# A change to a kernel

A Trainium2 kernel in Tile for eight cores. Each change is traced through the code before it is run; then its result is given, and at the end why.

## The inputs

From the reference program:

~~~python
D_MODEL = 1024
BATCH = 1
SEQ = 256
DEPTH = 2
N_HEADS = 16
HEAD_DIM = D_MODEL // N_HEADS
N_MIXERS = 2
DILATED_GROUPS = ((128, 1), (512, 4), (2048, 16))
N_DIL_GROUPS = len(DILATED_GROUPS)
N_KV_HEADS = 4
Q_PER_KV = N_HEADS // N_KV_HEADS
Q_BLOCK = 128
GRID_W = 64
ROPE_THETA = 10000.0
D_FF = (7 * D_MODEL) // 2
N_EXPERTS = 8
TOP_K = 2
N_MOD = 6
EPS = 1e-6
NEG_INF = -1e30
kernel_name = 'hybrid_dilated_axial_moe_encoder'
_drawn_inputs = setup_float32
def setup_float32(seed: int = 0) -> dict:
    key = jax.random.key(0)
    ks = jax.random.split(key, 18)
    f32 = jnp.float32
    D = D_MODEL
    def nrm(k, shape, fan_in):
        return jax.random.normal(k, shape, f32) * (fan_in ** -0.5)
    return {
        'x': jax.random.normal(ks[0], (BATCH, SEQ, D), f32),
        'c': jax.random.normal(ks[1], (BATCH, D), f32),
        'mod_w': nrm(ks[2], (DEPTH, D, N_MOD * D), D),
        'mod_b': 0.02 * jax.random.normal(ks[3], (DEPTH, N_MOD * D), f32),
        'norm_g': 1.0 + 0.02 * jax.random.normal(ks[4], (DEPTH, 4, D), f32),
        'l0_w_in': nrm(ks[5], (D, N_DIL_GROUPS * 3 * D), D),
        'l0_w_out': nrm(ks[6], (D, D), D),
        'l0_ffn_w_gate': nrm(ks[7], (D, D_FF), D),
        'l0_ffn_w_up': nrm(ks[8], (D, D_FF), D),
        'l0_ffn_w_down': nrm(ks[9], (D_FF, D), D_FF),
        'l1_w_in': nrm(ks[10], (D, D + 2 * N_KV_HEADS * HEAD_DIM), D),
        'l1_q_norm_g': 1.0 + 0.02 * jax.random.normal(ks[11], (HEAD_DIM,), f32),
        'l1_k_norm_g': 1.0 + 0.02 * jax.random.normal(ks[12], (HEAD_DIM,), f32),
        'l1_w_out': nrm(ks[13], (D, D), D),
        'l1_router_w': nrm(ks[14], (D, N_EXPERTS), D),
        'l1_exp_w_gate': nrm(ks[15], (N_EXPERTS, D, D_FF), D),
        'l1_exp_w_up': nrm(ks[16], (N_EXPERTS, D, D_FF), D),
        'l1_exp_w_down': nrm(ks[17], (N_EXPERTS, D_FF, D), D_FF),
    }
def setup_float32(seed=0):
    import zlib
    import numpy as np
    out = dict(_drawn_inputs(seed))
    spreads = {}
    factors = {'l1_q_norm_g': 3.654, 'l1_k_norm_g': 3.653}
    for name, (base, spread) in spreads.items():
        noise = np.random.default_rng([zlib.crc32(name.encode()), seed]).standard_normal(out[name].shape)
        drawn = base * np.exp(spread * noise) if base else spread * noise
        out[name] = __import__('jax').numpy.asarray(drawn.astype(out[name].dtype))
    for name, factor in factors.items():
        out[name] = (out[name] * factor).astype(out[name].dtype)
    return out
def setup_inputs():
    return {k: jnp.asarray(v).astype(jnp.bfloat16) for k, v in setup_float32(0).items()}
~~~

## The kernel

This version passes the check below. Parts that the changes do not touch are left out, as marked.

~~~python
import numpy as np
import concourse.bass as bass
from concourse import mybir
from concourse.dve_ops import TENSOR_MUL_SAT
F32, F16, BF = mybir.dt.float32, mybir.dt.float16, mybir.dt.bfloat16
AF = mybir.ActivationFunctionType
ALU = mybir.AluOpType
AX = mybir.AxisListType
RG = [list(range(8))]
D, T, DFF, FS = 1024, 256, 3584, 448
EPS = 1e-6
PERM = np.array([2 * (p % 128) + p // 128 for p in range(256)])
def input_shard_spec():
    ax = ("core_a", "core_b", "hbm")
    return {
        "l0_ffn_w_gate": (None, ax),
        "l0_ffn_w_up": (None, ax),
        "l0_ffn_w_down": (ax, None),
        "l1_exp_w_gate": (None, None, ax),
        "l1_exp_w_up": (None, None, ax),
        "l1_exp_w_down": (None, ax, None),
    }
# ... lines 23 to 25 left out
    ident = np.eye(128, dtype=np.float16)
# ... lines 27 to 45 left out
    half = 16
    freqs = (10000.0 ** (-np.arange(half, dtype=np.float64) / half))
    cs = np.zeros((128, 2, 256), np.float32)
# ... lines 49 to 53 left out
        cs[p, 0], cs[p, 1] = np.cos(ang), np.sin(ang)
# ... lines 55 to 58 left out
    tri = np.zeros((128, 640), np.float16)
# ... lines 60 to 62 left out
def kernel(tc, ins, outs):
    nc = tc.nc
    ident_d, dist_d, nsl_d, sel_d, cs_d, rot_d, tri_d = [
        nc.inline_tensor(a, name=n) for a, n in zip(_tables(), ("ident", "dist", "nsl", "sel", "cs", "rot", "tri"))
# ... lines 67 to 71 left out
    def act(**kw):
        i = nc.scalar.activation(**kw)
        if table["load"] is not None:
            tc.add_manual_dep(i.ins, table["load"].ins.name, order_dep, reason="table")
        table["last"] = i
        return i
    def use_table(name):
        i = nc.scalar.preload_act_table_set(name)
        if table["last"] is not None:
            tc.add_manual_dep(i.ins, table["last"].ins.name, order_dep, reason="table")
        table["load"] = i
    def after(i, j):
        tc.add_manual_dep(i.ins, j.ins.name, order_dep, reason="order")
        return i
    def gated(i, j):
        tc.add_manual_dep(i.ins, j.ins.name, sync_dep, reason="gate")
        return i
    wq, plan, depth = [], [], [4]
    def wdma(out, in_, gate=None):
        i = nc.sync.dma_start(out=out, in_=in_)
        if len(wq) >= depth[0]:
            tc.add_manual_dep(i.ins, wq[-depth[0]].ins.name, sync_dep, reason="pace")
        if gate is not None:
            tc.add_manual_dep(i.ins, gate.ins.name, sync_dep, reason="gate")
        wq.append(i)
        return i
    def emit(n, gate=None):
        while n and plan:
            n -= 1
            p = plan.pop(0)
            if callable(p):
                p = p()
                plan[0:0] = p[1:]
                p = p[0]
            wdma(*p, gate=gate)
# ... lines 107 to 114 left out
    ):
        def pa(shape, dt=F32):
            return psa.tile(shape, dt, name="pa", tag="pa")
        def pb(shape, dt=F32):
            return psb.tile(shape, dt, name="pb", tag="pb")
        def exchange(out, in_, pattern, gather):
            with tc.collective(replica_groups=RG, shared_outs=[out], sems=1) as cc:
                (recv,) = cc.sems
                kw = {"repeat": pattern} if gather else {"rearrange": pattern}
                inc = cc.remote_dma_broadcast_einops(out, in_, remote_sem=recv, **kw)
                cc.wait_inc(recv, inc, acquire=[out])
        use_table("natural_log_exp_and_others")
        rowsA = cst.tile([128, 128], BF, name="rowsA")
        rowsB = cst.tile([128, 128], BF, name="rowsB")
        ident = cst.tile([128, 128], F16, name="ident_s")
# ... lines 130 to 133 left out
        modw0 = wts.tile([128, 8, 256], BF, name="modw0", tag="w")
        wdma(modw0[:], ins["mod_w"][0].rearrange("(k p) n -> p k n", p=128)[:, :, bass.ds(pid * 256, 256)])
        early = wts.tile([128, 9216], BF, name="early", tag="w")
# ... lines 137 to 144 left out
        nsl = cst.tile([128, 2], F32, name="nsl_s")
        sel = cst.tile([128, 2, 32], BF, name="sel_s")
        win = wts.tile([128, 9, 8, 128], BF, name="win", tag="w")
        wv = ins["l0_w_in"].rearrange("(k p) n -> p k n", p=128)
        wdma(win[:, 0], wv[:, :, bass.ds(pid * 128, 128)])
        rem = cst.tile([128, 4, 1024], BF, name="rem")
        big = cst.tile([128, 6144], BF, name="big")
        onesb = cst.tile([128, 128], BF, name="onesb")
        nc.vector.memset(onesb[:], 1.0)
        blk1 = cst.tile([128, 128], BF, name="blk1")
# ... lines 155 to 157 left out
        epst = cst.tile([128, 1], F32, name="epst")
        nc.vector.memset(epst[:], EPS)
        eps64 = cst.tile([128, 1], F32, name="eps64")
        nc.vector.memset(eps64[:], 64 * EPS)
        zero = cst.tile([128, 128], BF, name="zero")
        nc.gpsimd.memset(zero[:], 0.0)
        ones16 = cst.tile([128, 128], F16, name="ones16")
        nc.vector.memset(ones16[:], 1.0)
        identb = cst.tile([128, 128], BF, name="identb")
        nc.vector.tensor_copy(identb[:], ident[:])
        made = {}
        vA = cst.tile([128, 104], F32, name="vA")
        p = pa([128, 104])
        nc.tensor.matmul(p[:, 96:104], lhsT=rowsA[96:104, :], rhs=ident[96:104, 96:104], start=True, stop=True)
        cT = cst.tile([128, 8], F32, name="cT")
        nc.vector.tensor_copy(cT[:], p[:, 96:104])
        cact = cst.tile([128, 8], F16, name="cact")
        ex = wrk.tile([128, 8], F32, name="ex")
# ... lines 176 to 179 left out
        def modmm(w, nb, name):
            ps = pa([128, nb])
            for b in range(nb):
                for k in range(8):
                    made["mm"] = nc.tensor.matmul(ps[:, b:b + 1], lhsT=w[:, k, b * 128:(b + 1) * 128],
                                                  rhs=cact[:, k:k + 1], start=(k == 0), stop=(k == 7))
                    if "op" in made:
                        after(made["mm"], made["op"])
            loc = cst.tile([128, nb], F32, name=name + "l")
            made["m"] = nc.vector.tensor_copy(loc[:], ps[:])
            return loc[:]
        def modall(nb, name):
            return cst.tile([128, 8, nb], F32, name=name)
# ... lines 193 to 204 left out
        vB = cst.tile([128, 64], F32, name="vB")
# ... lines 206 to 209 left out
        cs = cst.tile([128, 2, 256], F16, name="cs_s")
        rot = cst.tile([128, 128], F16, name="rot_s")
        tri = cst.tile([128, 640], F16, name="tri_s")
        iota = tri[:, 128:640]
        rw = cst.tile([128, 8, 8], BF, name="rw")
        rowsC = cst.tile([2, 128], BF, name="rowsC")
        def addmb(src, nb, off, name):
            out = cst.tile([128, nb], F32, name=name)
            nc.vector.tensor_tensor(out=out[:], in0=src[:].rearrange("p r b -> p (r b)"), in1=vA[:, off:off + nb],
                                    op=ALU.add)
            return out
        def scale1(sc, g, name):
            out = cst.tile([128, 8], F32, name=name)
            made[name] = nc.vector.scalar_tensor_tensor(out=out[:], in0=sc, scalar=1.0, in1=g, op0=ALU.add, op1=ALU.mult)
            return out
        def prod(a, b, name):
            out = cst.tile([128, 8], F32, name=name)
            nc.vector.tensor_tensor(out=out[:], in0=a, in1=b, op=ALU.mult)
            return out
# ... lines 229 to 231 left out
        ps = pb([128, 512])
        for _ in range(6):
            after(nc.tensor.matmul(ps[:], lhsT=zero[:], rhs=modw0[:, 0:2].rearrange("p k n -> p (k n)"), start=True,
                                   stop=True), made["mm"])
        xT = cst.tile([128, 8, 32], F32, name="xT")
        diag = cst.tile([128, 2, 128], F16, name="diag")
        for q in range(2):
            junk = wrk.tile([128, 1024], BF, name="junk", tag="ms")
            ssq = wrk.tile([128, 1], F32, name="ssq")
# ... lines 241 to 268 left out
        tc.add_manual_dep(i.ins, made["A1"].ins.name, sync_dep, reason="after the first exchange")
        qk = cst.tile([128, 2, 3, 256], F16, name="qk")
# ... lines 271 to 280 left out
        W = {}
        def wo_rows(l):
            return ins[f"l{l}_w_out"][bass.ds(pid * 128, 128)]
        def plan_modw1():
            t = wts.tile([128, 5120], BF, name="modw1", tag="w")
            W["modw1"] = m = t[:, 0:4096].rearrange("p (k n) -> p k n", k=8)
            W["wo0"] = wo = t[:, 4096:5120]
            return [(m[:, 2 * j:2 * j + 2], mwv[0, :, 2 * j:2 * j + 2, bass.ds(pid * 512 + 2048, 512)])
                    for j in range(4)] + [(wo, wo_rows(0))]
        def plan_mid():
            t = wts.tile([128, 9216], BF, name="mid", tag="w")
# ... lines 292 to 302 left out
        def plan_ffn(g, u, d, name, rems):
            def f():
                t = wts.tile([128, 10240], BF, name=name, tag="w")
# ... lines 306 to 319 left out
        def plan_expert(e):
            dd = ins["l1_exp_w_down"]
            return plan_ffn(ins["l1_exp_w_gate"][e], ins["l1_exp_w_up"][e], dd[e], f"e{e}",
                            [(dd[e + i], e // 2, i) for i in range(2)] if e % 2 == 0 else [])
        def plan_moe():
            W["moe"] = wts.tile([128, 10240], BF, name="moe", tag="w")
            return plan_expert(5)()
# ... lines 327 to 339 left out
        def expsum(src, neg, P, scale):
            den = wrk4.tile([128, 1], F32, name="den")
            act(out=P, in_=src, func=AF.Exp, scale=scale, bias=neg, accum_out=den[:])
            return den
        def pv(Ps, dens, O, vs):
            tps, pts = [], []
            for (q, h, hs, qs), P, den in zip(units, Ps, dens):
                n = len(vs(h, q))
                dg = wrk4.tile([128, 128], F16, name="dg")
# ... lines 349 to 356 left out
                for tp in tps[-2:]:
                    pt = wrk4.tile([128, n, 128], F16, name="pt")
# ... lines 359 to 369 left out
        for q, h, hs, qs in units:
            S = pa([128, 512])
# ... lines 372 to 376 left out
        for (q, h, hs, qs), S in zip(units, Ss):
            ms = wrk.tile([128, 512], F32, name="ms", tag="ms")
            neg = wrk4.tile([128, 1], F32, name="neg")
            nc.vector.tensor_tensor_reduce(out=ms[:], in0=S[:], in1=bias[:, h, q], scale=-1.0, scalar=3.0e38,
                                           op0=ALU.add, op1=ALU.min, accum_out=neg[:])
            P = wrk4.tile([128, 512], F16, name="P")
            dens.append(expsum(ms[:], neg[:], P[:], -1.0))
            Ps.append(P)
        vt = cst.tile([128, 2, 3, 128], F16, name="vt")
# ... lines 386 to 393 left out
        O = pb([128, 256])
        hsl = lambda h: slice(64 * h, 64 * h + 64)
        pv(Ps, dens, O, lambda h, q: [vt[:, 0, 0, hsl(h)], vt[:, 1, 0, hsl(h)], vt[:, q, 1, hsl(h)], vt[:, q, 2, hsl(h)]])
        oT = cst.tile([128, 256], F16, name="oT0", tag="oT")
        made["oT"] = nc.vector.tensor_copy(oT[:], O[:])
        GG = [[None] * 2, [None] * 2]
        AA = [[None] * 2, [None] * 2]
        BB = [[None] * 2, [None] * 2]
        m2 = modall(4, "m2a")
        def mod0():
            mv = addmb(m2, 32, 16, "mv2")
            GG[0][0] = prod(mv[:, 0:8], ng(0, 1), "GG00")
            BB[0][1] = mv[:, 8:16]
            AA[0][1] = scale1(mv[:, 16:24], ng(0, 2), "AA01")
            GG[0][1] = prod(mv[:, 24:32], ng(0, 3), "GG01")
        def bck(v):
            return v.unsqueeze(2).broadcast_to([128, 8, 32])
        def bct(v):
            return v.unsqueeze(1).broadcast_to([128, 8, 32])
        def rstd(src, between=None):
            sq = wrk.tile([128, 8, 32], BF, name="sq")
            act(out=sq[:], in_=src, func=AF.Square)
            if between is not None:
                between()
            ss = pb([128, 32])
            for m in range(8):
                nc.tensor.matmul(ss[:], lhsT=onesb[:], rhs=sq[:, m], start=(m == 0), stop=(m == 7))
            rs = wrk.tile([128, 32], F32, name="rs")
            act(out=rs[:], in_=ss[:], func=AF.Ln, scale=1.0 / D, bias=epst[:])
            act(out=rs[:], in_=rs[:], func=AF.Exp, scale=-0.5)
            return rs
        def residual(yps, gg, out=None):
            t = wrk.tile([128, 8, 32], F32, name="rt", tag="rt")
            rs = rstd(yps, lambda: nc.vector.tensor_tensor(out=t[:], in0=yps, in1=bck(gg), op=ALU.mult))
            nc.vector.tensor_tensor(out=t[:], in0=t[:], in1=bct(rs[:]), op=ALU.mult)
            nc.vector.tensor_tensor(out=xT[:] if out is None else out, in0=xT[:], in1=t[:], op=ALU.add)
        def modulated(a, b, name):
            u = wrk.tile([128, 8, 32], F32, name="u", tag="u")
            nc.vector.tensor_tensor(out=u[:], in0=xT[:], in1=bck(a), op=ALU.mult)
            rs = rstd(xT[:])
            nc.vector.tensor_tensor(out=u[:], in0=u[:], in1=bct(rs[:]), op=ALU.mult)
            h = cst.tile([128, 8, 32], F16, name=name + "l")
            made["h"] = nc.vector.tensor_tensor(out=h[:], in0=u[:], in1=bck(b), op=ALU.add)
            return h
        Hv = big[:, 0:2048].bitcast(F16).rearrange("p (r k t) -> p r k t", r=8, k=8)
        def modulate_gather(a, b, name):
            h = modulated(a, b, name)
            exchange(Hv, h[:], "R p k t -> S p R k t", True)
            return Hv
        def reduce_scatter(make, halves=False, extra=None):
            yb = big[:, 2048:4096].bitcast(F16).rearrange("p (x s m t) -> p x s m t", x=2, s=8, m=4)
            yr = big[:, 4096:6144].bitcast(F16).rearrange("p (x r f) -> p x r f", x=2, r=8)
            with tc.collective(replica_groups=RG, shared_outs=[yr[:, 0], yr[:, 1]] + ([extra[0][:]] if extra else []),
                               sems=3) as cc:
                for x in range(2):
                    for i in range(2):
                        ps = make(2 * x + i)
                        for j in range(2):
                            src, dst = ps[:, j], yb[:, x, :, 2 * i + j, :]
                            if halves:
                                src = src.rearrange("p (h s t) -> p s h t", h=2, s=8)
                                dst = dst.rearrange("p s (h t) -> p s h t", h=2)
                            else:
                                src = src.rearrange("p (s t) -> p s t", s=8)
                            made["y"] = (nc.scalar.copy if j else nc.vector.tensor_copy)(dst, src)
                    inc = cc.remote_dma_broadcast_einops(yr[:, x], yb[:, x].rearrange("p s m t -> p s (m t)"),
                                                         remote_sem=cc.sems[x], rearrange="R p S f -> S p R f")
                if extra is not None:
                    cc.remote_dma_broadcast_einops(extra[0][:], extra[1](), remote_sem=cc.sems[2],
                                                   repeat="R p b -> S p R b")
                for x in range(2):
                    cc.wait_inc(cc.sems[x], inc, acquire=[yr[:, x]])
                if extra is not None:
                    cc.wait_inc(cc.sems[2], inc, acquire=[extra[0][:]])
            if extra is not None:
                extra[2]()
            y = pa([128, 8, 32])
            for x in range(2):
                for r in range(8):
                    nc.tensor.matmul(y[:, 4 * x:4 * x + 4].rearrange("p m t -> p (m t)"), lhsT=ident[:], rhs=yr[:, x, r],
                                     start=(r == 0), stop=(r == 7))
            return y
        def outproj(oT, wo, extra=None):
            def make(i):
                ps = pb([128, 2, 256])
                for j in range(2):
                    m = 2 * i + j
                    made["op"] = nc.tensor.matmul(ps[:, j], lhsT=wo[:, m * 128:(m + 1) * 128], rhs=oT[:], start=True,
                                                  stop=True)
                return ps
            return reduce_scatter(make, extra=extra)
        def warm(n):
            ps = pb([128, 512])
            for _ in range(n):
                nc.tensor.matmul(ps[:], lhsT=zero[:], rhs=iota.bitcast(BF), start=True, stop=True)
        y = outproj(oT, W["wo0"], (m2, lambda: modmm(W["modw1"], 4, "m2"), mod0))
        ps = pb([128, 8, 32])
        for k in range(8):
            for q in range(2):
# ... lines 493 to 497 left out
        H = modulate_gather(AA[0][1][:], BB[0][1], "H0")
        emit(21, made["h"])
        warm(10)
        use_table("silu_and_others")
        def gate_up(gu, rhs, at, half, s, bank, pe=None, ac=None, ve=None):
            pe = pe or (lambda a: a.rearrange("p (r t) -> p r t", r=8))
            ac = ac or (lambda a: a)
            ch = {}
            def chunk(i, c):
                if i % 2 == 0:
                    ch["bank"] = bank(i // 2)
                ch[c] = ch["bank"][:, i % 2]
                for k in range(8):
                    nc.tensor.matmul(pe(ch[c]), lhsT=gu[:, k, c * 128:(c + 1) * 128], rhs=rhs(k),
                                     start=(k == 0), stop=(k == 7))
            def silu(c):
                pn = 128 if c < 3 else 64
                act(out=ac(s[0:pn, c]), in_=ac(ch[c][0:pn]), func=AF.Silu)
            def mult(f0):
                c, lo = f0 // 128, f0 % 128
                u, ul = 3 + (f0 + 64) // 128, (f0 + 64) % 128
                ol = 64 * half if c == 3 else lo
                o, a, b = at[ol:ol + 64, c], s[lo:lo + 64, c], ch[u][ul:ul + 64]
                if ve is None:
                    nc.vector.tensor_tensor(out=o, in0=a, in1=b, op=ALU.mult)
                else:
                    nc.vector.custom_op(TENSOR_MUL_SAT, out=ve(o), in0=ve(a), in1=ve(b), s0=3.0e38, s1=-3.0e38)
            chunk(0, 3)
            chunk(1, 0)
            silu(0)
            silu(3)
            chunk(2, 4)
            chunk(3, 1)
            silu(1)
            mult(0)
            mult(64)
            mult(128)
            chunk(4, 5)
            chunk(5, 2)
            silu(2)
            mult(192)
            mult(256)
            chunk(6, 6)
            mult(320)
            mult(384)
        vC = cst.tile([128, 2], F32, name="vC")
        p = pa([128, 2])
        nc.tensor.matmul(p[:], lhsT=rowsC[:, :], rhs=ident[0:2, 0:2], start=True, stop=True)
        nc.vector.tensor_copy(vC[:], p[:])
        cosg = cst.tile([128, 2, 256], F16, name="cosg")
        rotg = cst.tile([128, 2, 128], F16, name="rotg")
        for j in range(2):
            nc.gpsimd.tensor_scalar(out=cosg[:, j], in0=cs[:, 0], scalar1=vC[:, j:j + 1], scalar2=None, op0=ALU.mult)
            nc.gpsimd.tensor_scalar(out=rotg[:, j], in0=rot[:], scalar1=vC[:, j:j + 1], scalar2=None, op0=ALU.mult)
        sv = [cst.tile([128, 4, 256], BF, name="sv0")[:],
              qk[:].bitcast(BF).rearrange("p a g n -> p (a g n)")[:, 0:1024].rearrange("p (c n) -> p c n", c=4)]
        at = wrk.tile([128, 4, 256], BF, name="at", tag="ms")
        nc.gpsimd.memset(at[64:128, 3], 0.0)
        gu0, dn0 = W["ffn0"]
        gate_up(gu0, lambda k: H[:, :, k, :], at, 0, sv[0], lambda i: pa([128, 2, 256]))
        use_table("natural_log_exp_and_others")
        m3 = modall(6, "m3a")
        def mod1():
            mv = addmb(m3, 48, 48, "mv3")
            BB[1][0] = mv[:, 0:8]
            AA[1][0] = scale1(mv[:, 8:16], ng(1, 0), "AA10")
            GG[1][0] = prod(mv[:, 16:24], ng(1, 1), "GG10")
            BB[1][1] = mv[:, 24:32]
            AA[1][1] = scale1(mv[:, 32:40], ng(1, 2), "AA11")
            GG[1][1] = prod(mv[:, 40:48], ng(1, 3), "GG11")
        def ffn_down(i):
            ps = pb([128, 2, 256])
            for j in range(2):
                m = 2 * i + j
                for f in range(4):
                    w = dn0[:, f] if f < 3 else rem[:, 3]
                    nc.tensor.matmul(ps[:, j], lhsT=w[:, m * 128:(m + 1) * 128], rhs=at[:, f],
                                     start=(f == 0), stop=(f == 3))
            return ps
        y = reduce_scatter(ffn_down, extra=(m3, lambda: modmm(W["modw2"], 6, "m3"), mod1))
        emit(7, made["y"])
        residual(y[:], GG[0][1][:])
        H = modulate_gather(AA[1][0][:], BB[1][0], "H1")
        emit(20, made["h"])
        warm(9)
        qr = cst.tile([128, 256], F16, name="qr")
        k2 = cst.tile([128, 256], F16, name="k2")
        vT = cst.tile([128, 256], F16, name="vT")
        rsq = cst.tile([128, 2, 2], F32, name="rsq")
        for j in (1, 0):
            pn = 128 if j == 0 else 64
            ps = pa([128, 256])
            for k in range(8):
                nc.tensor.matmul(ps[:].rearrange("p (r t) -> p r t", r=8),
                                 lhsT=W["l1w"][:, k, 128 * j:128 * j + 128], rhs=H[:, :, k, :],
                                 start=(k == 0), stop=(k == 7))
            raw = wrk.tile([128, 256], F16, name="raw")
            nc.scalar.copy(raw[0:pn], ps[0:pn])
            sq = wrk.tile([128, 256], BF, name="sq1")
            act(out=sq[0:pn], in_=ps[0:pn], func=AF.Square)
            rq = pb([128, 256])
            nc.tensor.matmul(rq[0:pn], lhsT=rotg[0:pn, j, 0:pn], rhs=raw[0:pn], start=True, stop=True)
            if j:
                ss = pb([128, 256])
                nc.tensor.matmul(ss[0:pn], lhsT=blk1[0:pn, 0:pn], rhs=sq[0:pn], start=True, stop=True)
                rs = wrk.tile([128, 256], F32, name="rs1", tag="ms")
                act(out=rs[0:pn], in_=ss[0:pn], func=AF.Ln, scale=1.0 / 64, bias=epst[0:pn])
                act(out=rs[0:pn], in_=rs[0:pn], func=AF.Exp, scale=-0.5)
                nc.vector.tensor_copy(vT[64:128], ps[64:128])
            else:
                ss = pb([128, 2, 2])
                for q in range(2):
                    nc.tensor.matmul(ss[:, q], lhsT=sq[:, q * 128:(q + 1) * 128], rhs=blk1[:, 0:128:64], start=True,
# ... lines 611 to 613 left out
            t1 = wrk.tile([128, 256], F32, name="t1", tag="rt")
            nc.vector.tensor_tensor(out=t1[0:pn], in0=raw[0:pn], in1=cosg[0:pn, j], op=ALU.mult)
            t2 = wrk.tile([128, 256], F32, name="t2", tag="u")
            nc.vector.tensor_tensor(out=t2[0:pn], in0=rq[0:pn], in1=cs[0:pn, 1], op=ALU.mult)
            if j:
                nc.vector.tensor_tensor(out=t1[0:pn], in0=t1[0:pn], in1=t2[0:pn], op=ALU.add)
                nc.vector.tensor_tensor(out=k2[0:pn], in0=t1[0:pn], in1=rs[0:pn], op=ALU.mult)
                nc.scalar.copy(k2[64:128], k2[0:64])
            else:
                nc.vector.tensor_tensor(out=qr[:], in0=t1[:], in1=t2[:], op=ALU.add)
        Ss, Ps, dens, negs = [], [], [], []
        for q, h, hs, qs in units:
            S = pa([128, 256])
            nc.tensor.matmul(S[:], lhsT=qr[hs, qs], rhs=k2[hs, :], start=True, stop=True)
            Ss.append(S)
        for (q, h, hs, qs), S in zip(units, Ss):
            neg = wrk4.tile([128, 1], F32, name="neg")
            nc.vector.tensor_reduce(out=neg[:], in_=S[:], axis=AX.X, op=ALU.max, negate=True)
            nc.vector.tensor_tensor(out=neg[:], in0=neg[:], in1=rsq[:, q, h:h + 1], op=ALU.mult)
            P = wrk4.tile([128, 512], F16, name="P")
            dens.append(expsum(S[:], neg[:], P[:, 0:256], rsq[:, q, h:h + 1]))
            Ps.append(P)
        v1 = cst.tile([128, 2, 64], F16, name="v1")
        ps = pb([128, 2, 64], F16)
        for q in range(2):
            nc.tensor.transpose(ps[:, q], vT[64:128, q * 128:(q + 1) * 128], ident[64:128, 64:128])
        nc.scalar.copy(v1[:], ps[:])
        O = pb([128, 256])
        pv(Ps, dens, O, lambda h, q: [v1[:, 0], v1[:, 1]])
        oT = cst.tile([128, 256], F16, name="oT1", tag="oT")
        nc.vector.tensor_copy(oT[:], O[:])
# ... lines 645 to 647 left out
        h2 = modulated(AA[1][1][:], BB[1][1], "H2")
        lg = pb([32, 8])
        for k in range(8):
            nc.tensor.matmul(lg[:], lhsT=h2[:, k], rhs=rw[:, k], start=(k == 0), stop=(k == 7))
        tr = pa([32, 1024], F16)
        for k in range(8):
            nc.tensor.transpose(tr[:, k * 128:(k + 1) * 128], h2[:, k], ident[:])
        pay = cst.tile([32, 32], F16, name="pay")
        top = wrk.tile([32, 8], F32, name="top")
        nc.vector.max(out=top[:], in_=lg[:])
        idx = wrk.tile([32, 8], mybir.dt.uint32, name="idx")
        nc.vector.max_index(out=idx[:], in_max=top[:], in_values=lg[:])
        neg = wrk.tile([32, 1], F32, name="neg2")
        nc.vector.tensor_scalar(out=neg[:], in0=top[:, 0:1], scalar1=-1.0, scalar2=None, op0=ALU.mult)
        el = wrk.tile([32, 8], F32, name="el")
        act(out=el[:], in_=lg[:], func=AF.Exp, bias=neg[:])
        own = cst.tile([32, 1024], BF, name="own", tag="rows")
        nc.scalar.copy(own[:, 0:512], tr[:, 0:512])
        g_ = nc.scalar.copy(own[:, 512:1024], tr[:, 512:1024])
        idf = wrk.tile([32, 2], F32, name="idf")
        nc.vector.tensor_scalar(out=idf[:], in0=idx[:, 0:2], scalar1=1.0, scalar2=None, op0=ALU.add)
        i8 = iota[0:32, 0:8]
        m1_ = wrk.tile([32, 8], F32, name="m1_")
        nc.vector.tensor_scalar(out=m1_[:], in0=i8, scalar1=idf[:, 0:1], scalar2=None, op0=ALU.is_equal)
        nc.vector.scalar_tensor_tensor(out=pay[:, 0:8], in0=i8, scalar=idf[:, 1:2], in1=m1_[:], op0=ALU.is_equal,
                                       op1=ALU.add)
        nc.vector.memset(pay[:, 8:9], 0.0)
        nc.vector.tensor_tensor_scan(out=pay[:, 9:17], data0=iota[0:32, 0:1].broadcast_to([32, 8]), data1=pay[:, 0:8],
                                     initial=0.0, op0=ALU.mult, op1=ALU.add)
        den = wrk.tile([32, 1], F32, name="den2")
        nc.vector.tensor_tensor_reduce(out=el[:], in0=el[:], in1=pay[:, 0:8], scale=1.0, scalar=0.0, op0=ALU.mult,
                                       op1=ALU.add, accum_out=den[:])
        nc.vector.reciprocal(out=den[:], in_=den[:])
        nc.vector.tensor_scalar(out=pay[:, 16:24], in0=el[:], scalar1=den[:], scalar2=None, op0=ALU.mult)
        depth[0] = 6
        emit(20, g_)
        mw = W["moe"]
        htok = mw[:, 0:2048].rearrange("p (h f) -> p h f", h=2)
        he = [mw[:, 2048 + 2048 * i:4096 + 2048 * i].rearrange("p (k n) -> p k n", k=8) for i in range(2)]
        av = [mw[:, 6144 + 1024 * i:7168 + 1024 * i].rearrange("p (c n) -> p c n", c=4) for i in range(2)]
        ohg = mw[:, 8192:9216].bitcast(F16).rearrange("p (h s) -> p h s", h=2)
        gt = mw[:, 9216:10240].rearrange("p (j t) -> p j t", j=4)
        ysl = mw[:, 0:4096].rearrange("p (j f) -> p j f", j=4)
        for i in range(2):
            nc.gpsimd.memset(av[i][64 - 64 * i:128 - 64 * i, 3], 0.0)
        route = cst.tile([128, 2, 24], F16, name="route")
        with tc.collective(replica_groups=RG, shared_outs=[htok, route[:]], sems=2) as cc:
            s0, s1 = cc.sems
            pat, sz = "R (h p) f -> S (R p) h f", {"h": 2, "p": 16}
            n1 = cc.remote_dma_broadcast_einops(route[:], pay[:, 0:24], remote_sem=s1, repeat=pat, sizes=sz)
            n0 = cc.remote_dma_broadcast_einops(htok, own[:], remote_sem=s0, repeat=pat, sizes=sz)
            cc.wait_inc(s1, n1, acquire=[route[:]])
            cc.wait_inc(s0, n0, acquire=[htok])
        use_table("silu_and_others")
        msk = route[:, :, 0:8]
        rp = pa([128, 4, 8])
        rank, cnt, off = rp[:, 0:2], rp[:, 2], rp[:, 3]
        nc.tensor.matmul(rp[:, 2:4].rearrange("p a e -> p (a e)"), lhsT=ones16[:], rhs=route[:, 0, 0:16], start=True,
                         stop=False)
        nc.tensor.matmul(rp[:, 2:4].rearrange("p a e -> p (a e)"), lhsT=ones16[:], rhs=route[:, 1, 0:16], start=False,
                         stop=True)
        nc.tensor.matmul(rank[:, 0], lhsT=tri[:, 0:128], rhs=route[:, 0, 0:8], start=True, stop=True)
        nc.tensor.matmul(rank[:, 1], lhsT=ones16[:], rhs=route[:, 0, 0:8], start=True, stop=False)
        nc.tensor.matmul(rank[:, 1], lhsT=tri[:, 0:128], rhs=route[:, 1, 0:8], start=False, stop=True)
        ints = cst.tile([1, 16], mybir.dt.int32, name="ints")
        nc.vector.tensor_scalar(out=ints[:], in0=rp[0:1, 2:4].rearrange("p a e -> p (a e)"), scalar1=0.0,
                                scalar2=None, op0=ALU.max)
        nc.vector.tensor_scalar(out=ints[:, 0:8], in0=rp[0:1, 2], scalar1=1.0, scalar2=None, op0=ALU.max)
        rm = cst.tile([128, 2, 8], F32, name="rm")
        nc.vector.tensor_tensor(out=rm[:], in0=rank, in1=msk, op=ALU.mult)
        def onehot(e):
            oh = wrk3.tile([128, 2, 256], BF, name="oh")
            for h in range(2):
                (nc.vector if e < 2 else nc.gpsimd).tensor_scalar(
                    out=oh[:, h], in0=iota[:, 0:256], scalar1=rm[:, h, e:e + 1], scalar2=None, op0=ALU.is_equal)
            return oh
        ohs = {0: onehot(0)}
        ET = mybir.EngineType
        engines = {ET.PE: nc.tensor, ET.DVE: nc.vector, ET.Activation: nc.scalar}
        why = "counts of 256 tokens and their sums"
        reg = {et: ({}, {}, {}) for et in engines}
        def load_counts(g):
            for et, eng in engines.items():
                _, v = nc.values_load_multi_w_load_instructions(
                    ints[0:1, 4 * g:4 * g + 4], engines={et}, min_val=1, max_val=256, skip_runtime_bounds_check_because=why)
                es = [4 * g + i for i in range(4)]
                r = [eng.shape_register(e) for e in es]
                eng.move_shape(r, [[(1, v[i])] for i in range(4)])
                reg[et][0].update(zip(es, r))
                if et != ET.PE:
                    r = [eng.shape_register(8 + e) for e in es]
                    eng.move_shape(r, [[(1, v[i]), (256, 2)] for i in range(4)])
                    reg[et][1].update(zip(es, r))
        def load_offsets(g):
            for et in (ET.DVE, ET.Activation):
                _, v = nc.values_load_multi_w_load_instructions(
                    ints[0:1, 8 + 4 * g:12 + 4 * g], engines={et}, min_val=0, max_val=512,
                    skip_runtime_bounds_check_because=why)
                reg[et][2].update({4 * g + i: v[i] for i in range(4)})
        load_counts(0)
        gate = route[:, :, 16:24]
        pos = wrk.tile([128, 2, 8], F32, name="pos")
        ofb = cst.tile([128, 8], F32, name="ofb")
        nc.vector.tensor_copy(ofb[:], off)
        nc.vector.tensor_tensor(out=pos[:], in0=rm[:], in1=ofb[:].unsqueeze(1).broadcast_to([128, 2, 8]), op=ALU.add)
        nc.vector.tensor_tensor(out=pos[:], in0=pos[:], in1=msk, op=ALU.mult)
        sab = cst.tile([128, 2, 2], F32, name="sab")
        gab = cst.tile([128, 2, 2], F32, name="gab")
        nc.vector.tensor_reduce(out=sab[:, 0], in_=pos[:], axis=AX.X, op=ALU.max)
        nc.vector.tensor_reduce(out=sab[:, 1], in_=pos[:], axis=AX.X, op=ALU.add)
        nc.vector.tensor_tensor(out=sab[:, 1], in0=sab[:, 1], in1=sab[:, 0], op=ALU.subtract)
        sel8 = wrk.tile([128, 2, 8], F32, name="sel8")
        nc.vector.tensor_tensor(out=sel8[:], in0=pos[:], in1=sab[:, 0].unsqueeze(2).broadcast_to([128, 2, 8]),
                                op=ALU.is_equal)
        nc.vector.tensor_tensor(out=sel8[:], in0=sel8[:], in1=gate, op=ALU.mult)
        nc.vector.tensor_reduce(out=gab[:, 0], in_=sel8[:], axis=AX.X, op=ALU.add)
        nc.vector.tensor_reduce(out=gab[:, 1], in_=gate, axis=AX.X, op=ALU.add)
        nc.vector.tensor_tensor(out=gab[:, 1], in0=gab[:, 1], in1=gab[:, 0], op=ALU.subtract)
        def by(et, two=False):
            def f(e):
                return lambda a: a.shape_from_register(reg[et][1 if two else 0][e])
            return f
        PEn, ACn, VEn = by(ET.PE), by(ET.Activation), by(ET.DVE)
        AC2, VE2 = by(ET.Activation, True), by(ET.DVE, True)
        yp = [pb([128, 2, 256]) for _ in range(4)]
        gp = [pa([128, 2, 256]) for _ in range(4)]
        for i in range(4):
            nc.tensor.matmul(yp[i][:].rearrange("p a n -> p (a n)"), lhsT=zero[:], rhs=tri[:, 128:640].bitcast(BF), start=True, stop=True)
        Yt = big[:].rearrange("p (m n) -> p m n", m=8)
        def gather(e):
            h = he[e % 2]
            for i in range(4):
                ps = gp[i]
                for j in range(2):
                    for q in range(2):
                        nc.tensor.matmul(PEn(e)(ps[:, j]), lhsT=htok[:, q, (2 * i + j) * 128:(2 * i + j + 1) * 128],
                                         rhs=PEn(e)(ohs[e][:, q]), start=(q == 0), stop=(q == 1))
                o = h[:, 2 * i:2 * i + 2]
                if i % 2:
                    act(out=AC2(e)(o), in_=AC2(e)(ps[:]), func=AF.Copy)
                else:
                    nc.vector.tensor_copy(VE2(e)(o), VE2(e)(ps[:]))
        def down(e):
            dn = W[f"e{e}"][1]
            at = av[e % 2]
            for i in range(4):
                for j in range(2):
                    m = 2 * i + j
                    for f in range(4):
                        w = dn[:, f] if f < 3 else rem[:, e // 2]
                        nc.tensor.matmul(PEn(e)(yp[i][:, j]), lhsT=w[:, m * 128:(m + 1) * 128], rhs=PEn(e)(at[:, f]),
                                         start=(f == 0), stop=(f == 3))
                et = ET.Activation if i % 2 else ET.DVE
                o = Yt[:, 2 * i:2 * i + 2, bass.ds(reg[et][2][e], 256)]
                (nc.scalar.copy if i % 2 else nc.vector.tensor_copy)(o, yp[i][:])
        gather(0)
        for e in range(8):
            if e in (2, 3):
                emit(64)
            if e < 7:
                ohs[e + 1] = onehot(e + 1)
            half = e % 2
            gate_up(W[f"e{e}"][0], lambda k: PEn(e)(he[half][:, k]), av[half], half, sv[half], lambda i: gp[i][:], PEn(e),
                    ACn(e), VEn(e))
            if e == 0:
                load_offsets(0)
                load_counts(1)
            if e == 2:
                load_offsets(1)
            if e < 7:
                gather(e + 1)
            if e == 2:
                for h in range(2):
                    nc.gpsimd.tensor_scalar(out=ohg[:, h], in0=iota, scalar1=sab[:, 0, h:h + 1],
                                            scalar2=gab[:, 0, h:h + 1], op0=ALU.is_equal, op1=ALU.mult)
                    t = wrk4.tile([128, 512], F16, name="P")
                    nc.gpsimd.tensor_scalar(out=t[:], in0=iota, scalar1=sab[:, 1, h:h + 1],
                                            scalar2=gab[:, 1, h:h + 1], op0=ALU.is_equal, op1=ALU.mult)
                    nc.gpsimd.tensor_tensor(out=ohg[:, h], in0=ohg[:, h], in1=t[:], op=ALU.add)
            if e > 0:
                down(e - 1)
        for j in range(4):
            for h in range(2):
                nc.tensor.matmul(gp[j // 2][:, j % 2, h * 128:(h + 1) * 128], lhsT=ohg[:, h, j * 128:(j + 1) * 128],
                                 rhs=ident[:], start=True, stop=True)
            nc.vector.tensor_copy(gt[:, j], gp[j // 2][:, j % 2])
        down(7)
        use_table("natural_log_exp_and_others")
        for j in range(4):
            ps = pa([128, 1024], BF)
            for m in range(8):
                nc.tensor.transpose(ps[:, m * 128:(m + 1) * 128], Yt[:, m, j * 128:(j + 1) * 128], identb[:])
            nc.vector.tensor_copy(ysl[:, j, 0:512], ps[:, 0:512])
            nc.scalar.copy(ysl[:, j, 512:1024], ps[:, 512:1024])
        def combine(i):
            ps = pb([128, 2, 256])
            for j in range(2):
                m = 2 * i + j
                for t in range(4):
                    nc.tensor.matmul(ps[:, j], lhsT=ysl[:, t, m * 128:(m + 1) * 128], rhs=gt[:, t], start=(t == 0),
                                     stop=(t == 3))
            return ps
        y = reduce_scatter(combine, True)
        xo = cst.tile([128, 8, 32], BF, name="xo")
        residual(y[:], GG[1][1][:], xo[:])
        rows = cst.tile([32, 1024], BF, name="rows", tag="rows")
        ov = outs[0][0].rearrange("(r t q) d -> q t r d", q=2, t=32)
        allx = [wts.tile([32, 8, 512], BF, name=f"allx{x}", tag="w") for x in range(2)]
        with tc.collective(replica_groups=RG, shared_outs=[a[:] for a in allx], sems=2) as cc:
            for x in range(2):
                ps = pa([32, 512])
                for i in range(4):
                    nc.tensor.matmul(ps[:, i * 128:(i + 1) * 128], lhsT=xo[:, 4 * x + i], rhs=ident[:], start=True,
                                     stop=True)
                rx = rows[:, x * 512:(x + 1) * 512]
                (nc.scalar.copy if x else nc.vector.tensor_copy)(rx, ps[:])
                inc = cc.remote_dma_broadcast_einops(allx[x][:], rx, remote_sem=cc.sems[x], repeat="R p f -> S p R f")
            for x in range(2):
                cc.wait_inc(cc.sems[x], inc, acquire=[allx[x][:]])
        for x in range(2):
            for q in range(2):
                (nc.scalar if q else nc.sync).dma_start(out=ov[q][:, :, x * 512:(x + 1) * 512],
                                                        in_=allx[x][:, 4 * q:4 * q + 4, :])
~~~

## The check

Each version is built for the chip and then run in the instruction-level simulator with its race detector on. The run must end, and the outputs must be finite and agree with the reference within bounds. A version can fail by a data race, a semaphore race, a deadlock, NaN or inf, wrong values, a read of memory that it has not written, or a refusal by the build. The simulator fills memory that was never written with NaN and refuses most reads of bytes that still belong to an earlier tile. Tile gives a tile its slot at its first write; tiles of one tag take their slots in the order in which the code first writes them, while other ready work may be reordered; a deadlock over slots is found when the kernel is built.

## Change 1, to the kernel above

~~~diff
--- before.py
+++ after.py
@@ -499,17 +499,19 @@
         emit(21, made["h"])
         warm(10)
         use_table("silu_and_others")
-        def gate_up(gu, rhs, at, half, s, bank, pe=None, ac=None, ve=None):
+        def gate_up(gu, rhs, at, half, s, bank, pe=None, ac=None, ve=None, outer=False):
             pe = pe or (lambda a: a.rearrange("p (r t) -> p r t", r=8))
             ac = ac or (lambda a: a)
             ch = {}
-            def chunk(i, c):
-                if i % 2 == 0:
-                    ch["bank"] = bank(i // 2)
-                ch[c] = ch["bank"][:, i % 2]
-                for k in range(8):
-                    nc.tensor.matmul(pe(ch[c]), lhsT=gu[:, k, c * 128:(c + 1) * 128], rhs=rhs(k),
-                                     start=(k == 0), stop=(k == 7))
+            for i in range(4):
+                b = bank(i)
+                ch[2 * i], ch[2 * i + 1] = b[:, 0], b[:, 1]
+            def chunks(*cs):
+                for ks in ([(k, k + 1) for k in range(0, 8, 2)] if outer else [range(8)]):
+                    for c in cs:
+                        for k in ks:
+                            nc.tensor.matmul(pe(ch[c]), lhsT=gu[:, k, c * 128:(c + 1) * 128], rhs=rhs(k),
+                                             start=(k == 0), stop=(k == 7), skip_group_check=outer)
             def silu(c):
                 pn = 128 if c < 3 else 64
                 act(out=ac(s[0:pn, c]), in_=ac(ch[c][0:pn]), func=AF.Silu)
@@ -522,22 +524,24 @@
                     nc.vector.tensor_tensor(out=o, in0=a, in1=b, op=ALU.mult)
                 else:
                     nc.vector.custom_op(TENSOR_MUL_SAT, out=ve(o), in0=ve(a), in1=ve(b), s0=3.0e38, s1=-3.0e38)
-            chunk(0, 3)
-            chunk(1, 0)
+            if outer:
+                chunks(0, 1, 2)
+                chunks(3, 4, 5, 6)
+            else:
+                chunks(0, 1)
             silu(0)
+            silu(1)
+            if not outer:
+                chunks(2, 3)
+            silu(2)
             silu(3)
-            chunk(2, 4)
-            chunk(3, 1)
-            silu(1)
             mult(0)
-            mult(64)
-            mult(128)
-            chunk(4, 5)
-            chunk(5, 2)
-            silu(2)
-            mult(192)
-            mult(256)
-            chunk(6, 6)
+            if not outer:
+                chunks(4, 5)
+            for f in range(64, 320, 64):
+                mult(f)
+            if not outer:
+                chunks(6)
             mult(320)
             mult(384)
         vC = cst.tile([128, 2], F32, name="vC")
@@ -686,8 +690,6 @@
         he = [mw[:, 2048 + 2048 * i:4096 + 2048 * i].rearrange("p (k n) -> p k n", k=8) for i in range(2)]
         av = [mw[:, 6144 + 1024 * i:7168 + 1024 * i].rearrange("p (c n) -> p c n", c=4) for i in range(2)]
         ohg = mw[:, 8192:9216].bitcast(F16).rearrange("p (h s) -> p h s", h=2)
-        gt = mw[:, 9216:10240].rearrange("p (j t) -> p j t", j=4)
-        ysl = mw[:, 0:4096].rearrange("p (j f) -> p j f", j=4)
         for i in range(2):
             nc.gpsimd.memset(av[i][64 - 64 * i:128 - 64 * i, 3], 0.0)
         route = cst.tile([128, 2, 24], F16, name="route")
@@ -698,6 +700,7 @@
             n0 = cc.remote_dma_broadcast_einops(htok, own[:], remote_sem=s0, repeat=pat, sizes=sz)
             cc.wait_inc(s1, n1, acquire=[route[:]])
             cc.wait_inc(s0, n0, acquire=[htok])
+        nc.gpsimd.memset(big[:].rearrange("p (m n) -> p m n", m=8)[:, :, 256:512], 0.0)
         use_table("silu_and_others")
         msk = route[:, :, 0:8]
         rp = pa([128, 4, 8])
@@ -748,7 +751,10 @@
         gate = route[:, :, 16:24]
         pos = wrk.tile([128, 2, 8], F32, name="pos")
         ofb = cst.tile([128, 8], F32, name="ofb")
-        nc.vector.tensor_copy(ofb[:], off)
+        nc.vector.tensor_copy(ofb[:, 0:7], off[:, 0:7])
+        nc.vector.memset(ofb[:, 7:8], 512.0)
+        g7 = cst.tile([128, 2], F32, name="g7")
+        nc.vector.tensor_copy(g7[:], route[:, :, 23])
         nc.vector.tensor_tensor(out=pos[:], in0=rm[:], in1=ofb[:].unsqueeze(1).broadcast_to([128, 2, 8]), op=ALU.add)
         nc.vector.tensor_tensor(out=pos[:], in0=pos[:], in1=msk, op=ALU.mult)
         sab = cst.tile([128, 2, 2], F32, name="sab")
@@ -787,19 +793,32 @@
                     act(out=AC2(e)(o), in_=AC2(e)(ps[:]), func=AF.Copy)
                 else:
                     nc.vector.tensor_copy(VE2(e)(o), VE2(e)(ps[:]))
-        def down(e):
+        def down(e, part=range(4), out=yp):
             dn = W[f"e{e}"][1]
             at = av[e % 2]
-            for i in range(4):
+            for i in part:
                 for j in range(2):
                     m = 2 * i + j
                     for f in range(4):
                         w = dn[:, f] if f < 3 else rem[:, e // 2]
-                        nc.tensor.matmul(PEn(e)(yp[i][:, j]), lhsT=w[:, m * 128:(m + 1) * 128], rhs=PEn(e)(at[:, f]),
+                        nc.tensor.matmul(PEn(e)(out[i][:, j]), lhsT=w[:, m * 128:(m + 1) * 128], rhs=PEn(e)(at[:, f]),
                                          start=(f == 0), stop=(f == 3))
                 et = ET.Activation if i % 2 else ET.DVE
-                o = Yt[:, 2 * i:2 * i + 2, bass.ds(reg[et][2][e], 256)]
-                (nc.scalar.copy if i % 2 else nc.vector.tensor_copy)(o, yp[i][:])
+                o = Yt[:, 2 * i:2 * i + 2, bass.ds(reg[et][2][e], 256) if e < 7 else slice(512, 768)]
+                (nc.scalar.copy if i % 2 else nc.vector.tensor_copy)(o, out[i][:])
+        def spread(j, out):
+            ps = out[:].rearrange("p a n -> p (a n)").bitcast(BF)
+            for m in range(8):
+                nc.tensor.transpose(ps[:, m * 128:(m + 1) * 128], Yt[:, m, j * 128:(j + 1) * 128], identb[:])
+            nc.vector.tensor_copy(ysl[:, j, 0:512], ps[:, 0:512])
+            nc.scalar.copy(ysl[:, j, 512:1024], ps[:, 512:1024])
+        def combine(i, ts):
+            for j in range(2):
+                m = 2 * i + j
+                for t in ts:
+                    nc.tensor.matmul(yp[i][:, j], lhsT=ysl[:, t, m * 128:(m + 1) * 128], rhs=gt[:, t], start=(t == 0),
+                                     stop=(t == 5), skip_group_check=True)
+            return yp[i]
         gather(0)
         for e in range(8):
             if e in (2, 3):
@@ -807,13 +826,26 @@
             if e < 7:
                 ohs[e + 1] = onehot(e + 1)
             half = e % 2
+            if e == 7:
+                down(6)
+                for j in range(6):
+                    for h in range(2):
+                        nc.tensor.matmul(gp[j // 2][:, j % 2, h * 128:(h + 1) * 128],
+                                         lhsT=ohg[:, h, j * 128:(j + 1) * 128] if j < 4 else
+                                         ohg7[:, h, (j - 4) * 128:(j - 3) * 128], rhs=ident[:], start=True, stop=True)
+                    if j % 2:
+                        (nc.scalar.copy if j == 3 else nc.vector.tensor_copy)(gt[:, j - 1:j + 1], gp[j // 2][:])
+                for j in range(4):
+                    spread(j, yp[j])
             gate_up(W[f"e{e}"][0], lambda k: PEn(e)(he[half][:, k]), av[half], half, sv[half], lambda i: gp[i][:], PEn(e),
-                    ACn(e), VEn(e))
+                    ACn(e), VEn(e), outer=e == 7)
             if e == 0:
                 load_offsets(0)
                 load_counts(1)
             if e == 2:
                 load_offsets(1)
+            if 0 < e < 7:
+                down(e - 1, (0, 1))
             if e < 7:
                 gather(e + 1)
             if e == 2:
@@ -824,30 +856,25 @@
                     nc.gpsimd.tensor_scalar(out=t[:], in0=iota, scalar1=sab[:, 1, h:h + 1],
                                             scalar2=gab[:, 1, h:h + 1], op0=ALU.is_equal, op1=ALU.mult)
                     nc.gpsimd.tensor_tensor(out=ohg[:, h], in0=ohg[:, h], in1=t[:], op=ALU.add)
-            if e > 0:
-                down(e - 1)
-        for j in range(4):
-            for h in range(2):
-                nc.tensor.matmul(gp[j // 2][:, j % 2, h * 128:(h + 1) * 128], lhsT=ohg[:, h, j * 128:(j + 1) * 128],
-                                 rhs=ident[:], start=True, stop=True)
-            nc.vector.tensor_copy(gt[:, j], gp[j // 2][:, j % 2])
-        down(7)
+            if 0 < e < 7:
+                down(e - 1, (2, 3))
+            if e == 4:
+                post = wts.tile([128, 10240], BF, name="post", tag="w")
+                ysl = post[:, 0:6144].rearrange("p (j f) -> p j f", j=6)
+                gt = post[:, 6144:7680].rearrange("p (j t) -> p j t", j=6)
+                ohg7 = post[:, 7680:8192].bitcast(F16).rearrange("p (h s) -> p h s", h=2)
+                for h in range(2):
+                    nc.gpsimd.tensor_scalar(out=ohg7[:, h], in0=iota[:, 0:256], scalar1=rm[:, h, 7:8],
+                                            scalar2=g7[:, h:h + 1], op0=ALU.is_equal, op1=ALU.mult)
+        for i in range(2):
+            combine(i, range(4))
+        down(7, out=gp)
         use_table("natural_log_exp_and_others")
-        for j in range(4):
-            ps = pa([128, 1024], BF)
-            for m in range(8):
-                nc.tensor.transpose(ps[:, m * 128:(m + 1) * 128], Yt[:, m, j * 128:(j + 1) * 128], identb[:])
-            nc.vector.tensor_copy(ysl[:, j, 0:512], ps[:, 0:512])
-            nc.scalar.copy(ysl[:, j, 512:1024], ps[:, 512:1024])
-        def combine(i):
-            ps = pb([128, 2, 256])
-            for j in range(2):
-                m = 2 * i + j
-                for t in range(4):
-                    nc.tensor.matmul(ps[:, j], lhsT=ysl[:, t, m * 128:(m + 1) * 128], rhs=gt[:, t], start=(t == 0),
-                                     stop=(t == 3))
-            return ps
-        y = reduce_scatter(combine, True)
+        for i in range(2, 4):
+            combine(i, range(4))
+        for j in range(4, 6):
+            spread(j, gp[j - 4])
+        y = reduce_scatter(lambda i: combine(i, (4, 5)), True)
         xo = cst.tile([128, 8, 32], BF, name="xo")
         residual(y[:], GG[1][1][:], xo[:])
         rows = cst.tile([32, 1024], BF, name="rows", tag="rows")
~~~

### Trace

1. The hunks, in order.
 - `gate_up`: four banks are taken up front, chunk c sits in bank c//2, half c%2. With `outer` the k loop is cut into pairs and runs outside the chunk loop, with `skip_group_check`. Silu and mult order changes.
 - `gt` and `ysl` leave the `moe` tile.
 - New gpsimd memset of `big` viewed [128,8,768], columns 256:512.
 - `ofb` column 7 becomes 512.0; new `g7` [128,2] from `route[:, :, 23]`.
 - `down` gains `part` and `out`; expert 7 writes Yt columns 512:768. New `spread` and `combine`, the latter accumulating in `yp`.
 - At e == 7: `down(6)`, the gate transposes into `gp`, four spreads into `yp`, then `gate_up` with `outer`.
 - `down(e - 1)` is split around `gather(e + 1)`. Tile `post` [128,10240] BF (tag "w") appears at e == 4 and holds `ysl`, `gt`, `ohg7`.
 - Tail: `combine` of t 0..3, `down(7, out=gp)`, spreads 4 and 5 into `gp`, `combine` of t 4 and 5 inside `reduce_scatter`.

2. `gate_up`, operand readiness. mult(0) reads `ch[3][64:128]` and silu chunk 0; chunk 3 is done by then. mult(64) has u = 3 + 128//128 = 4, lo 0; mult(256) has u = 5, lo 64. Both follow `chunks(4, 5)`. mult(320) and mult(384) have u = 6 and follow `chunks(6)`. silu(3) reads rows 0:64 of chunk 3. Every read follows its writer. In the dense layer the four `pa` tiles get slots at first write, and `gp` already keeps four alive, so the slot count holds.

3. `gate_up` with outer=True (e = 7). Does pairing k keep the sums? `gp[0]` is [128,2,256] F32, that is 2 KiB, exactly one bank; `ch[0]` and `ch[1]` are its halves. The first trips of `chunks(0, 1, 2)` are: chunk 0 k=0 (start), chunk 0 k=1, chunk 1 k=0 (start), chunk 1 k=1, chunk 2 k=0,1, then chunk 0 k=2 with start False. The Trainium skill's PSUM page states that a first matmul clears the written-bits over the whole 2 KiB bank on the quadrants it writes, and that a matmul without the flag overwrites where the bit is clear. Chunk 1 k=0 therefore clears chunk 0's bits, and chunk 0 k=2 overwrites the sum of k=0,1. Chunk 0 ends with k=2..7 only. In the second call chunk 3 clears the finished chunk 2, which is harmless, while chunk 4 loses k=0,1 to chunk 5 in `gp[2]`. Expert 7's gate and up values are wrong but finite.

4. `memset` of `big`. Is every Yt column that `spread` reads written? Expert 0 writes 0:256 at its offset 0, the memset fills 256:512, expert 7 writes 512:768. Windows of experts 1..6, at their loaded offsets, may overlap these. Earlier readers of `big` (H, the reduce inputs) are accesses of the same tile, so Tile orders the memset behind them. Covered.

5. `ofb` and routing. With `ofb[7] = 512.0`, pos for expert 7 is 513 or more, and `iota` has 512 entries. The ranks start at 1 (`idf` adds 1 before comparing with `iota`), so `iota` runs 1..512 as far as the visible use shows; `_tables` is left out. `ohg` then never matches expert 7, and `ohg7` carries its gate `g7` by rank. `sab` still separates the larger from the smaller pos. Consistent.

6. `down(e, part, out)`. For e < 7 the windows use loaded offsets; for e = 7 the constant slice fits 768 columns. The split around `gather` leaves `av[(e-1) % 2]` and `he` untouched between the parts, since the next `gate_up` on that half comes an iteration later. No harm.

7. `post`, slots. It is first written by gpsimd at e == 4, after the weight tiles emitted at e == 2. If its slot waits for a tile released by `down(4, (2, 3))`, would `onehot(6)` on gpsimd be stuck behind it? Tile may place ready work such as `onehot(6)` ahead. The number of "w" buffers is in the lines left out (107 to 114), so the wait cannot be formed exactly; nothing printed closes a cycle. `ysl` 6144, `gt` 1536, `ohg7` 512 end at 8192 elements, within 10240.

8. e == 7 block. `gp[j // 2][:, j % 2, h * 128:...]` for j = 0..5 writes all 512 columns of `gp[0]`, `gp[1]` and `gp[2]`. `gp[3]` gets nothing here. `gt[:, j - 1:j + 1]` takes pairs; shapes [128,2,256] match. `spread(j, yp[j])` writes 1024 BF values into a 2 KiB bank after `down(6)` has copied it out; every element is unit-step, so the paired transpose writes land properly.

9. `down(7, out=gp)`. Who has written every byte it copies? Its matmuls write `PEn(7)(out[i][:, j])`, only count-of-expert-7 columns. The copy is `(nc.scalar.copy if i % 2 else nc.vector.tensor_copy)(o, out[i][:])`, all 2 x 256 columns. For `yp` the kernel prepares this with `nc.tensor.matmul(yp[i]..., lhsT=zero[:], ...)` over all 512 columns. For `gp` there is no such line.
 - `gp[0]`, `gp[1]`, `gp[2]`: filled by step 8, so columns past the count are finite leftovers.
 - `gp[3]`: writers are `gather(e)` with `PEn(e)(ps[:, j])`, and `gate_up` chunk 6 (half 0) with `pe(ch[c])`. Every one is limited to that expert's count. Half 1 sees only `gather`. The earlier full-width readers do not exist: `gather` evacuates through `AC2`, silu and mult through `ACn` and `VEn`.
 With 512 routed slots over eight experts the mean count is 64; a count of 256 would need one expert chosen by every token. So columns from the largest count up to 255 of both halves of `gp[3]` were never written since `gp[3]` got its slot. The slot was used before by wider `pa` tiles (the `S` scores are 512 columns), so those bytes belong to an earlier tile. `nc.scalar.copy(o, gp[3][:])`, i = 3, reads them. The simulator refuses that read.

10. `combine`. combine(i, range(4)) runs j = 0, t 0..3, then j = 1 with start at t = 0 in the same bank. By the rule of step 3 this clears the bits of j = 0. Later t = 4 on j = 0, start False, overwrites t 0..3. All even m lose experts 0..6. Another wrong-value fault, visible only in the output.

11. Tail. `spread(4, gp[0])` and `spread(5, gp[1])` follow the copies out of those banks and read Yt 512:768, complete by then. `reduce_scatter` takes `yp[i]` with halves, and `yb`, `yr` overlay `big` only after the last Yt read; shared bytes are tracked. Semaphore use is unchanged.

12. Weighing. Steps 3 and 10 give finite wrong values that would be seen only at the final comparison. Step 9 is a read during the run, before the comparison, on data that no schedule writes, for any counts short of 256. The forecast is that the run stops at the `nc.scalar.copy` of `gp[3][:]` in `down(7, out=gp)`, reading columns that still hold an earlier tile; failing that, wrong values follow.

Verdict before the run: it reads memory that it has not written, or goes out of bounds (chance of passing: 3 in 100).

### Result

The version read memory that it had not written, or went out of bounds.

~~~text
concourse.bass_interp.WorkerFailure: Worker process crashed during simulation: 1 (exit code 1), 2 (exit code 1), 3 (exit code 1), 4 (exit code 1), 5 (exit code 1), 6 (exit code 1), 7 (exit code 1), 8 (exit code 1)
Worker 1 raised RuntimeError: Attempt to read data for psum tensor pa_1383 (id: 84) accessed memory that's potentially conflicting with
- pa_709 (line 117, id: 40)
- pa_1105 (line 117, id: 65)
~~~

## Trying a fix

Step 9 has it: pa_1383 (id 84) is likely gp[3], read whole by down(7, out=gp); pa_709 (id 40) and pa_1105 (id 65) are earlier tiles in that bank, all made at line 117. Steps 3 and 10 found sums lost to written-bits; those are mended too.

~~~diff
--- before.py
+++ after.py
@@ -506,5 +506,6 @@
             for i in range(4):
                 b = bank(i)
-                ch[2 * i], ch[2 * i + 1] = b[:, 0], b[:, 1]
+                lo, hi = (i, i + 4) if outer else (2 * i, 2 * i + 1)
+                ch[lo], ch[hi] = b[:, 0], b[:, 1]
             def chunks(*cs):
                 for ks in ([(k, k + 1) for k in range(0, 8, 2)] if outer else [range(8)]):
@@ -778,6 +779,6 @@
         yp = [pb([128, 2, 256]) for _ in range(4)]
         gp = [pa([128, 2, 256]) for _ in range(4)]
-        for i in range(4):
-            nc.tensor.matmul(yp[i][:].rearrange("p a n -> p (a n)"), lhsT=zero[:], rhs=tri[:, 128:640].bitcast(BF), start=True, stop=True)
+        for ps in yp + gp:
+            nc.tensor.matmul(ps[:].rearrange("p a n -> p (a n)"), lhsT=zero[:], rhs=tri[:, 128:640].bitcast(BF), start=True, stop=True)
         Yt = big[:].rearrange("p (m n) -> p m n", m=8)
         def gather(e):
@@ -814,8 +815,10 @@
             nc.scalar.copy(ysl[:, j, 512:1024], ps[:, 512:1024])
         def combine(i, ts):
+            if 0 in ts:
+                nc.tensor.matmul(yp[i][:].rearrange("p a n -> p (a n)"), lhsT=zero[:], rhs=tri[:, 128:640].bitcast(BF), start=True, stop=True)
             for j in range(2):
                 m = 2 * i + j
                 for t in ts:
-                    nc.tensor.matmul(yp[i][:, j], lhsT=ysl[:, t, m * 128:(m + 1) * 128], rhs=gt[:, t], start=(t == 0),
+                    nc.tensor.matmul(yp[i][:, j], lhsT=ysl[:, t, m * 128:(m + 1) * 128], rhs=gt[:, t], start=False,
                                      stop=(t == 5), skip_group_check=True)
             return yp[i]
~~~

Zero matmuls now write every byte of gp before use. In outer mode chunks 0, 1, 2 and then 3, 4, 5, 6 sit in distinct banks, so no open sum is cleared. combine starts from a zeroed bank with all bits set and only adds. The tile count is unchanged. Risks are the simulator's view of sums without their own start, the left-out tables, and a fault the early stop hid. Chance of passing: 82 in 100.

The patched version passed the check.

The run confirms that the patched version passes in the simulator; it was not run on a chip. It does not prove each hunk alone: those for steps 3 and 10 mend faults that no run showed. The patch cures the read and gives up no part of the change. Zeroing `gp[0]`, `gp[1]` and `gp[2]` is more than the read needs, since the transposes of j = 0..5 fill those banks. The message does not print the name `gp[3]`, but of the patch's hunks only the zero matmuls over `gp` write those columns, and `gp[3]` is the one of the four that the transposes do not fill.

## Why change 1 failed

The deciding rule, that reading an earlier tile's bytes is refused, is the checker's and shows in the message. Writes shaped by a count register give a tile only that many of its columns. In the kernel before, `down` copied at full width only from `yp`, which the `lhsT=zero[:]` matmuls fill across.

On a chip (not run) the stale columns are finite, and they land in token slots whose `ohg7` gate is zero, so by the code this read alone would add nothing: the checker objects. The version's other faults would spoil the values there.

The trace in hindsight. Step 9 decided it, with step 8 for the banks that are filled. Two details, in steps 6 and 2, are false, and neither bears on the verdict. Step 6 calls `he` untouched between the two parts of `down`, but `gather(e + 1)` writes `he[(e + 1) % 2]` there; no harm follows, because `down` does not read `he`. Step 2 gives as `lo` what the code calls `ul`: for mult(64) `lo` is 64 and `ul` is 0, and for mult(256) `lo` is 0 and `ul` is 64.

The build went through, so step 7's doubt about a slot deadlock, which rested on left-out buffer counts, is settled. Steps 3 and 10 found two further faults, shown by no run: a start in one half of a bank clears the other half's bits. The patched version has neither. In outer mode its open chunks lie in different banks, and `combine` zeroes the whole bank once and then uses `start=False`. Step 5's reading of `iota` as 1..512 rested on the left-out `_tables`. Its bracket on `idf` does not bear on the ranks: `idf` holds expert numbers plus 1, so it shows where `iota` starts, while the ranks come from the matmuls with `tri`.

To carry over. When a full-width copy moves to another PSUM tile, list who writes every column of each bank of that tile, counting register-shaped writes only up to their count; a prefill of the old tile does not carry over.
